# A change to a kernel

A Trainium2 kernel in raw Bass. Each change is traced through the code before it is run; then its result is given, and at the end why.

## The inputs

From the reference program:

~~~python
D_MODEL = 2048
BATCH = 1
SEQ = 256
DEPTH = 1
N_MEM = 256
MLA_HEADS = 16
QK_NOPE_DIM = 128
QK_ROPE_DIM = 64
V_HEAD_DIM = 128
KV_LORA_RANK = 512
QK_HEAD_DIM = QK_NOPE_DIM + QK_ROPE_DIM
SOFTMAX_SCALE = QK_HEAD_DIM ** -0.5
ROPE_THETA = 10000.0
Q_BLOCK = 128
LRU_WIDTH = D_MODEL
LRU_BLOCKS = 16
LRU_BLOCK_DIM = LRU_WIDTH // LRU_BLOCKS
LRU_CONV_WIDTH = 4
LRU_C = 8.0
X_HEADS = 4
X_HEAD_DIM = 128
D_FF = 5632
FFN_CONV_WIDTH = 3
EPS = 1e-6
Q_COLS = MLA_HEADS * QK_HEAD_DIM
IN_SIZES = (Q_COLS, KV_LORA_RANK, QK_ROPE_DIM, LRU_WIDTH, LRU_WIDTH, D_MODEL, D_MODEL)
IN_COLS = sum(IN_SIZES)
IN_SPLIT_IDX = tuple(int(v) for v in np.cumsum(IN_SIZES)[:-1])
kernel_name = "hybrid_mla_rglru_gated_merge_layer"
~~~

The reference program's inputs, by name, type and shape:

~~~text
x: float32 [1, 256, 2048]
mem: float32 [1, 256, 2048]
positions: int32 [1, 256]
g_pre_mix: float32 [1, 2048]
g_post_mix: float32 [1, 2048]
w_in: float32 [1, 2048, 11840]
g_ckv: float32 [1, 512]
w_ukv: float32 [1, 512, 4096]
w_o_mla: float32 [1, 2048, 2048]
w_conv_lru: float32 [1, 4, 2048]
b_conv_lru: float32 [1, 2048]
w_rg: float32 [1, 16, 128, 128]
b_rg: float32 [1, 16, 128]
w_ig: float32 [1, 16, 128, 128]
b_ig: float32 [1, 16, 128]
lru_lambda: float32 [1, 2048]
w_o_lru: float32 [1, 2048, 2048]
w_out: float32 [1, 2048, 2048]
g_pre_x: float32 [1, 2048]
g_post_x: float32 [1, 2048]
g_mem: float32 [1, 2048]
w_cq: float32 [1, 2048, 512]
w_ck: float32 [1, 2048, 512]
w_cv: float32 [1, 2048, 512]
w_co: float32 [1, 512, 2048]
g_pre_ffn: float32 [1, 2048]
g_post_ffn: float32 [1, 2048]
w_up: float32 [1, 2048, 11264]
w_fconv: float32 [1, 3, 11264]
b_fconv: float32 [1, 11264]
w_down: float32 [1, 5632, 2048]
~~~

## The kernel

This version passes the check below. Parts that the changes do not touch are left out, as marked.

~~~python
from contextlib import ExitStack
import concourse.bass as bass
from concourse import mybir
F32 = mybir.dt.float32
F32R = mybir.dt.float32r
I32 = mybir.dt.int32
ALU = mybir.AluOpType
ACT = mybir.ActivationFunctionType
AX = mybir.AxisListType.X
P = 128
D = 2048
T = 256
# ... lines 13 to 16 left out
RT = RANK // P
# ... lines 18 to 20 left out
GROUPS = [(0, 16), (16, 16), (32, 12)]
EPS = 1e-6
SLOTS = 4
LEAD = 2
# ... lines 25 to 37 left out
MAGIC = 12582912.0
PI = 3.141592653589793
SCALE = QH ** -0.5
# ... lines 41 to 52 stand in the diff
        self.g0 = after.g_end if after else 0
        self.x0 = after.x_end if after else 0
        self.used, self.done, g = [], [], 0
        for e in ends:
            self.done += [g + j + 1 for j in range(e)]
            g += max(e, 1)
            self.used.append(g)
        self.steps, self.tiles = g, sum(ends)
        self.p_end = self.p0 + self.n * trips
# ... lines 62 to 68 stand in the diff
        return i * self.tiles + self.t0 + j
    def x(self, i, j):
        return i * self.tiles + self.x0 + j
# ... lines 72 to 78 stand in the diff
    def mark(self, ins):
        ins.then_inc(self.sem, 1)
        self.n += 1
        return ins
    def now(self):
        return self.off + self.n
    def wait(self):
        self.eng.wait_ge(self.sem, self.now())
    def link(self, ins):
        self.mark(ins)
        self.wait()
# ... lines 90 to 96 left out
PH_OL = Phase(PH_LRU, 4, [0, 0, 0, 2] * 2, crosses=False)
PH_WO = Phase(PH_OL, 4, [0] * 4)
PH_CK = Phase(PH_WO, 1, [0, 2, 0, 2])
PH_CQ = Phase(PH_CK, 1, [0, 2, 0, 2])
PH_CV = Phase(PH_CQ, 1, [0, 2, 0, 2])
PH_CO = Phase(PH_CV, 1, [0] * 4)
# ... lines 103 to 109 stand in the diff
    def w3(ap):
        return ap.rearrange("(k p) c -> p k c", p=P)
    w_in, w_ukv, w_om, w_ol, w_out = (w3(a[n][0]) for n in ("w_in", "w_ukv", "w_o_mla", "w_o_lru", "w_out"))
    w_ck, w_cv, w_cq, w_co = (w3(a[n][0]) for n in ("w_ck", "w_cv", "w_cq", "w_co"))
    w_up, w_dn = w3(a["w_up"][0]), w3(a["w_down"][0])
# ... lines 115 to 120 left out
    with ExitStack() as ctx:
        def sb(name, shape, dt=F32):
            return ctx.enter_context(nc.sbuf_tensor(name, shape, dt))
        def sem(name):
            return ctx.enter_context(nc.semaphore(name))
        raw = sb("raw", [P, SLOTS, 2048])
# ... lines 127 to 133 stand in the diff
        par = sb("par", [P, 6 * P])
        ident = sb("ident", [P, P])
# ... lines 136 to 138 left out
        cur = sb("cur", [P, 512])
# ... lines 140 to 142 left out
        ps = ctx.enter_context(nc.psum_tensor("ps", [P, 8, 512], F32))
        g_x, big_b = cols_in[:, 0:KT], cols_in[:, KT:KT + KT * T].rearrange("p (k t) -> p k t", k=KT)
        def s(c, n=1):
            return scr[:, c * T:(c + n) * T]
        a_tok = big_a[:, :, :].rearrange("p (m k) t -> p m (k t)", m=2)
# ... lines 148 to 153 stand in the diff
        ckv_tok = scr[:, 0:4 * T].rearrange("p (m d) -> p m d", m=2)
        ckv_junk = [s(8, 2), s(10, 2)]
        ckv_diag, x_diag = ([cur[:, n * P:(n + 1) * P] for n in at] for at in ((0, 1), (2, 3)))
# ... lines 157 to 173 left out
        junk, junk3 = ([scr[:, n * T:(n + 2) * T] for n in at] for at in ((0, 2), (12, 14)))
        diag = [mask[:, m * P:(m + 1) * P] for m in range(2)]
        x3_junk = scr[:, 0:2048]
        CQ = [big_b[:, j, :] for j in range(XH)]
# ... lines 178 to 183 stand in the diff
        dve_self, pool_self = sem("dve_self"), sem("pool_self")
        x_in = [sem(f"x_in{n}") for n in range(len(X_GROUPS))]
        x_rows_in = [sem(f"x_rows_in{m}") for m in range(2)]
        par_in, pos_in, gate_w_in, mem_in, x2_in = (
            sem(n) for n in ("par_in", "pos_in", "gate_w_in", "mem_in", "x2_in"))
        out_stored = sem("out_stored")
        consts_made, mask_made = sem("consts_made"), sem("mask_made")
# ... lines 191 to 213 left out
        g_mix_in, wo_mm, wo_sq, wo_gain = (sem(n) for n in ("g_mix_in", "wo_mm", "wo_sq", "wo_gain"))
        x2_out, x2_sq, x2_scale, x2_turned, x2_hi, x2_lo = (
            sem(n) for n in ("x2_out", "x2_sq", "x2_scale", "x2_turned", "x2_hi", "x2_lo"))
        g_x_in, co_mm, co_sq, co_gain, diag_made = (sem(n) for n in ("g_x_in", "co_mm", "co_sq", "co_gain", "diag_made"))
        x3_turned, x3_hi, x3_lo, x3_sq, x3_half, co_part, rr_mm = (
            sem(n) for n in ("x3_turned", "x3_hi", "x3_lo", "x3_sq", "x3_half", "co_part", "rr_mm"))
        x3_out = [sem(f"x3_out{m}") for m in range(2)]
# ... lines 221 to 226 stand in the diff
            if n % 4 == 3:
                eng.wait_ge(gemm_step, PH_WO.g0 + 8 * (n // 4 + 1))
            else:
                eng.wait_ge(wo_mm, 3 * (n // 4) + n % 4 + 1)
        def co_ready(eng, n):
            if n == 7:
                eng.wait_ge(gemm_step, PH_CO.g_end)
            else:
                eng.wait_ge(co_mm, n + 1)
        def wo_cols(n):
            return n // 2 % 2, slice((n // 4) * 1024 + (n % 2) * 512, (n // 4) * 1024 + (n % 2 + 1) * 512)
# ... lines 238 to 243 stand in the diff
            eng.dma_start(cols_in[:, cols], a["x_cols"][:, cols]).then_inc(x_in[n], 16)
        def load_rows(eng, m):
            eng.dma_start(a_tok[:, m, :], x_tok[:, m, :]).then_inc(x_rows_in[m], 16)
        def load_half(eng, c, k):
            eng.dma_start(raw[:, c, k * half:(k + 1) * half], w_in[:, 2 * c + k, OFF_CKV:OFF_LX]).then_inc(
                landed[c] if k else first_in[c], 16)
        def xst(h, n):
            at = 64 + 8 * h + 2 * n
# ... lines 252 to 254 left out
        def piece_size(ph, i, c):
# ... lines 256 to 259 left out
            last = isinstance(i, int) and i == ph.trips - 1
# ... lines 261 to 263 left out
        block = ctx.enter_context(nc.Block())
        def rounds(eng, ph, body, first_apart=False, last_apart=False):
            first, n = int(first_apart), ph.trips - last_apart
            if first_apart:
                body(0)
            if n - first == 1:
                body(first)
            else:
                with eng.Fori(first, n) as i:
                    body(i)
            if last_apart:
                body(ph.trips - 1)
        @block.sync
        def _(sp):
            def piece(ph, i, c, k, cols, src):
                if not isinstance(i, int) or ph.p(i, c) >= SLOTS:
                    sp.wait_ge(lo_done, ph.p(i, c) - SLOTS + 1)
                slot = (ph.p0 + c) % SLOTS
                dst = raw[:, slot, 0:k * cols].rearrange("p (k c) -> p k c", k=k)
                sp.dma_start(dst, src).then_inc(landed[slot], 16)
# ... lines 284 to 286 left out
            def plain(ph, w, base=0):
# ... lines 288 to 347 left out
            for p in range(16):
                k, c0 = 2 * (p % 8), (p // 8) * 1024
# ... lines 350 to 355 left out
            for (f0, fn), up, dn in zip(GROUPS, PH_UP, PH_DN):
                def up_cols(i):
                    for c in range(4):
                        wide(up, i, c, w_up, i * T + f0 * P + (0 if c < 2 else DFF))
                rounds(sp, up, up_cols)
# ... lines 361 to 367 stand in the diff
                sp.wait_ge(fin_out, count)
                sp.dma_start(out_tok[:, m, cols], out_sb[:, m, cols]).then_inc(out_stored, 16)
            for b in range(4):
                store(0, quarter(b), b + 1)
            for b in range(1, 4):
                store(1, quarter(b), 4 + b)
            sp.wait_ge(out_stored, 16 * 9)
        @block.tensor
        def _(pe):
# ... lines 377 to 387 left out
            def arrive(ph, i, c):
                pe.wait_ge(lo_done, ph.p(i, c) + 1)
# ... lines 390 to 445 left out
            def rows_mm(bank, src, k, m, c, cols, first, last):
                for t, (part, low) in enumerate(TERMS):
                    mm = pe.matmul(ps[:, bank, :], src[:, k, low * T + m * P:low * T + (m + 1) * P], wsp[:, c, part, cols],
                                   start=(first and t == 0), stop=(last and t == 2))
                return mm
# ... lines 451 to 472 left out
            for c in range(8):
                slot = c % SLOTS
                wv = [wsp[:, slot, part, 0:2 * half].rearrange("p (k c) -> p k c", k=2) for part in range(2)]
                for k in range(2):
                    x = hsp[:, 2 * c + k, :]
                    first, last = (c, k) == (0, 0), (c, k) == (7, 1)
# ... lines 479 to 503 left out
            def q_piece(ph, i, c, halfway=None):
                arrive(ph, i, c)
                for n, j in enumerate(Q_ORDER):
# ... lines 507 to 510 left out
                    def lhs(part, k):
                        w = wsp[:, c % SLOTS, part, 0:8 * QH].rearrange("p (k c) -> p k c", k=4)
                        return w[:, k, j * P:(j + 1) * P]
# ... lines 514 to 639 left out
            def o_lru(i):
                last = isinstance(i, int) and i == PH_OL.trips - 1
# ... lines 642 to 651 left out
            for p in range(16):
# ... lines 653 to 655 left out
                pair = (2 * (p % 8), 2 * (p % 8) + 1)
                for m, k in [(m, k) for m in range(2) for k in pair] if p == 0 else [(m, k) for k in pair for m in range(2)]:
                    if p == 0 and k == 0:
                        pe.wait_ge(tile_out, PH_OL.t_end - 2 + 2 * m)
                    for b in range(2):
                        at = (k % 2) * 1024 + b * 512
# ... lines 662 to 703 left out
            for c in range(4):
                arrive(PH_CV, 0, c)
                u, h = c // 2, c % 2
                for m in range(2):
                    if h == 0:
                        claim(PH_CV, 0, 2 * u + m)
                    def rhs(k, two):
                        both = wsp[:, c, :, :].rearrange("p h (k c) -> p h k c", k=8)
# ... lines 712 to 736 left out
            def turn_x3(m, ks):
                for k in ks:
# ... lines 739 to 744 left out
                    bank, n = X3_AT[k]
                    at = n * T + m * P
# ... lines 747 to 765 left out
            keep_warm(3)
            turn_x3(1, range(4))
# ... lines 768 to 774 stand in the diff
                            turn_x3(1, range(4, 8))
                        if k in (6, 10):
                            for m in range(2):
                                turn_x3(m, range(k + 2, k + 6))
                        pe.wait_ge(x3_lo, k + 1)
                    def rr_sum():
                        pe.wait_ge(diag_made, 2)
                        for m in range(2):
                            mm = pe.matmul(ps[:, 4, m * P:(m + 1) * P], ones[:, :], diag[m], start=True, stop=True)
                        mm.then_inc(rr_mm, 1)
                    if first:
                        high_first(up, 0)
                    for c in range(2):
                        wide_piece(up, i, c, asp, x3_ready if first else None, paced=first, skip=2 if first and c == 0 else 0)
                    wide_piece(up, i, 2, asp)
                    if first:
                        rr_sum()
                    wide_piece(up, i, 3, asp)
                if n == 0:
                    up_round(0, first=True)
                    with pe.Fori(1, up.trips) as i:
# ... lines 796 to 805 stand in the diff
                    pe.wait_ge(hid_lo, f0 + k + 1)
                    for m in (1, 0):
                        if k == 0 and m == 0:
                            pe.wait_ge(tile_out, up.t_end)
                        for b in range(4):
# ... lines 811 to 817 stand in the diff
                    for b in range(4):
                        for c in cs:
# ... lines 820 to 850 stand in the diff
                act.wait_ge(var_ready, n)
                act.activation(out_, in_, ACT.Sqrt, scale=scale).then_inc(root_ready, 1)
            def hi(ph, i, c):
                p0 = ph.p0 + c
                if isinstance(i, int) and ph.p(i, c) >= PIECES:
                    return
                if c >= SLOTS and c - SLOTS < ph.n:
                    act.wait_ge(gemm_step, ph.g(i, ph.used[c - SLOTS]))
                elif isinstance(i, int) and i and ph.n == SLOTS:
                    act.wait_ge(gemm_step, ph.g(i - 1, ph.used[c]))
                elif not isinstance(i, int) or ph.g(i, 0) > 0:
                    act.wait_ge(gemm_step, ph.g(i, 0))
                act.wait_ge(landed[p0 % SLOTS], ph.landed(i, c))
                n = piece_size(ph, i, c)
                act.activation(wsp[:, p0 % SLOTS, 0, 0:n], raw[:, p0 % SLOTS, 0:n], ACT.Copy).then_inc(hi_done, 1)
            def cross(ph, i, j, slot=None, bank=None, scaled=None, scale=1.0):
                slot = j % 4 if slot is None else slot
                bank = j % 4 if bank is None else bank
# ... lines 869 to 1051 left out
            def o_lru(i):
                first, last = (isinstance(i, int) and i == n for n in (0, PH_OL.trips - 1))
# ... lines 1054 to 1178 left out
            for m in range(2):
                for b in range(4):
# ... lines 1181 to 1184 left out
                    if m and b < 3:
# ... lines 1186 to 1189 left out
                        at = 19 if b == 1 else 9
# ... lines 1191 to 1196 left out
            act.activation(nst[:, 2, 11:12], nst[:, 2, 7:8], ACT.Sqrt, scale=1.0 / D, bias=nst[:, 2, 9:10]).then_inc(root_ready, 1)
            x3_high(range(8))
            hi(PH_UP[0], 0, 2)
            x3_high(range(8, 12))
            hi(PH_UP[0], 0, 3)
# ... lines 1202 to 1209 stand in the diff
                            m = i * 2 + f0 + e + v * FT
# ... lines 1211 to 1218 stand in the diff
                    pair(0)
                    if first:
                        root2(8, 3, slice(0, 2))
                        hi(up, i, 4)
                        hi(up, i, 5)
                    bias(0)
                    if not first:
                        hi(up, i, 4)
                    for e in range(2):
                        act.wait_ge(up_conv, i * 4 + 2 * f0 + e + 1)
                        act.activation(UC[e], UC[e], ACT.Gelu_apprx_tanh).then_inc(gelu_done, 1)
                    if not first:
                        hi(up, i, 5)
                    pair(1)
                    bias(1)
                    for e in range(2):
# ... lines 1235 to 1257 stand in the diff
            def y_rest(b):
                act.wait_ge(fin_sq, 5 + b)
                if b:
                    act.wait_ge(y_part, b)
# ... lines 1262 to 1268 stand in the diff
            y_square(1, LAST[0], 47)
            y_rest(3)
# ... lines 1271 to 1274 left out
            act.activation(st[:, 5:6], st[:, 48:49], ACT.Sqrt, scale=1.0 / D, bias=st[:, 51:52]).then_inc(root_ready, 1)
# ... lines 1276 to 1284 left out
        def _(dve):
            own = Tally(dve, dve_self)
            def lo(ph, i, c):
                p0 = ph.p0 + c
                if isinstance(i, int) and ph.p(i, c) >= PIECES:
                    return
                dve.wait_ge(hi_done, ph.p(i, c) + 1)
                n, slot = piece_size(ph, i, c), p0 % SLOTS
                dve.tensor_tensor(wsp[:, slot, 1, 0:n], raw[:, slot, 0:n], wsp[:, slot, 0, 0:n].bitcast(F32),
                                  ALU.subtract).then_inc(lo_done, 1)
            def add(ph, i, j, dst, slot=None, bank=None):
                slot = j % 4 if slot is None else slot
                bank = j % 4 if bank is None else bank
# ... lines 1298 to 1306 left out
            def newton(v, root_, r0, r):
# ... lines 1308 to 1311 left out
                ins = dve.tensor_tensor(r, r, r0, ALU.mult)
# ... lines 1313 to 1411 left out
            def q_out(ph, i):
                low, high = slice(0, 64), slice(64, P)
                moves = {1: [(low, QRAW, low), (high, QN[1], low)],
                         2: [(low, QN[1], high), (high, QRAW, high)]}
                for n, b in enumerate(Q_ORDER):
                    dve.wait_ge(cross_done, ph.x(i, n) + 1)
                    if b == 0:
                        ins = dve.tensor_tensor(QN[0], ps[:, b, 0:T], cr[:, n, :], ALU.add)
                    else:
                        for src, dst, to in moves[b]:
                            ins = dve.tensor_tensor(dst[to, :], ps[src, b, 0:T], cr[src, n, :], ALU.add)
# ... lines 1423 to 1527 left out
            def lru(i):
# ... lines 1529 to 1538 left out
                for d in (1, 2, 3):
                    for e in range(2):
                        dve.wait_ge(dve_self, own.now() - 1 + (e if d == 3 else 0))
                        ins = dve.scalar_tensor_tensor(out=XC[e][:, d:T], in0=XR[e][:, 0:T - d],
# ... lines 1543 to 1762 left out
            for part in range(2):
                cols = slice(part * 1024, part * 1024 + 1024)
                dve.wait_ge(hi_done, PH_UP[0].p(0, 2) + 1)
                ins = dve.tensor_tensor(wsp[:, 2, 1, cols], raw[:, 2, cols], wsp[:, 2, 0, cols].bitcast(F32), ALU.subtract)
                if part:
# ... lines 1768 to 1776 stand in the diff
                    def unit(v):
                        for e in range(2):
                            dve.wait_ge(tile_out, up.t(i, 2 * v + e) + 1)
                            dve.tensor_tensor(UR[2 * v + e], cr[:, 2 * v + e, :], RR, ALU.mult).then_inc(up_ready, 1)
                        for e in range(2):
                            m = i * 2 + f0 + e + v * FT
                            dve.wait_ge(up_bias, i * 4 + 2 * f0 + 2 * v + e + 1)
                            buf, src = UC[2 * v + e], UR[2 * v + e]
                            own.mark(dve.scalar_tensor_tensor(out=buf[:, 1:T], in0=src[:, 0:T - 1], scalar=col(W_F + P, m),
                                                              in1=buf[:, 1:T], op0=ALU.mult, op1=ALU.add))
                        for e in range(2):
                            m = i * 2 + f0 + e + v * FT
                            dve.wait_ge(dve_self, own.now() - 1 + e)
                            buf, src = UC[2 * v + e], UR[2 * v + e]
                            dve.scalar_tensor_tensor(out=buf[:, 2:T], in0=src[:, 0:T - 2], scalar=col(W_F, m),
# ... lines 1792 to 1797 stand in the diff
                        dve.wait_ge(x3_sq, 2)
                        dve.tensor_scalar(v, v, 1.0 / D, EPS, ALU.mult, ALU.add).then_inc(var_ready, 1)
# ... lines 1800 to 1817 left out
                    for e in range(2):
                        dve.wait_ge(hid_hi, i * 2 + f0 + e + 1)
                        m = hsp[:, bass.ds(i * 2 + e, 1), :].rearrange("p a t -> p (a t)")
# ... lines 1821 to 1858 stand in the diff
                else:
                    ins.then_inc(done, 1)
# ... lines 1861 to 1881 left out
            dn_y(0, 3)
            gain(0, 2)
# ... lines 1884 to 1889 stand in the diff
            fin(0, quarter(0))
            fin(0, quarter(1))
            dn_y(1, 1)
            gain(1, 1)
            fin(0, quarter(2))
# ... lines 1895 to 1901 stand in the diff
            own.mark(dve.tensor_tensor(y[1], y[1], ps[:, 7, T:2 * T], ALU.add))
            dve.wait_ge(y_half, 1)
            own.mark(dve.tensor_tensor(yg[:, 1, LAST[0]], y[0], g_row[:, LAST[0]], ALU.mult))
            dve.wait_ge(dn_done, n_dn + 9)
# ... lines 1906 to 1921 left out
        def _(pool):
# ... lines 1923 to 1951 left out
            n0 = own.n
# ... lines 1953 to 1957 left out
            def lru(i):
# ... lines 1959 to 1968 left out
                    pool.tensor_tensor(SQT[e], SQT[e], IG[e], ALU.mult).then_inc(lru_a, 1)
                assert own.n == n0 + 6
# ... lines 1971 to 1977 stand in the diff
                        pool.wait_ge(gelu_done, done + 1)
                        pool.wait_ge(up_conv, i * 4 + 2 * f0 + 2 + e + 1)
# ... lines 1980 to 1986 stand in the diff
          (W_CONV, "w_conv_lru"), (B_RG, "b_rg"), (B_IG, "b_ig"), (LAM, "lru_lambda"), (G_CKV, "g_ckv"), (B_F, "b_fconv")]
def kernel(**inputs):
# ... lines 1989 to 1996 left out
    for at, name in TABLES:
# ... lines 1998 to 2015 left out
~~~

## The check

Each version is built for the chip and then run in the instruction-level simulator with its race detector on. The run must end, and the outputs must be finite and agree with the reference within bounds. A version can fail by a data race, a semaphore race, a deadlock, NaN or inf, wrong values, a read of memory that it has not written, or a refusal by the build. The simulator fills memory that was never written with NaN and refuses most reads of bytes that still belong to an earlier tile. The race detector takes semaphore waits and drains, with what follows from them, as order. Queue order serves between TensorE's matmuls and transposes, except in the row-tile case below; on another engine it does not order a compute instruction's write after an earlier compute instruction's read, whatever the distance. It also counts as data races, when nothing orders them, two engines on one PSUM bank and 32-partition quadrant, reads included; two matmuls from different row tiles of one tiling mode into one bank and quadrant; and two Pool instructions in which different Q7 cores both read or both write the same 16 partitions, the cores being counted from each operand's start partition. A wait on an engine's compute instruction covers its earlier compute instructions. Most reads of SBUF or PSUM bytes last written under another tensor's name are refused, padding included.

## Change 1, to the kernel above

~~~diff
--- before.py
+++ after.py
@@ -41,12 +41,14 @@
 TERMS = [(0, 0), (1, 0), (0, 1)]
 XSCALE = 128 ** -0.5
 Q_ORDER = [1, 2, 0]
+DN_HALF = [("plain", 0), ("plain", 2), ("first", 1), ("made", 1), ("first", 3), ("made", 3),
+           ("plain", 4), ("first", 5), ("made", 5), ("first", 7), ("made", 7), ("plain", 6)]
 NEG = -1e30
 G_PRE_MIX, G_POST_MIX, G_PRE_X, G_POST_X, G_MEM, G_PRE_FFN, G_POST_FFN, B_CONV = range(0, 128, 16)
 W_CONV, B_RG, B_IG, LAM, G_CKV = 128, 192, 208, 224, 240
 W_F, B_F = 256, 640
 class Phase:
-    def __init__(self, after, trips, ends, crosses=True):
+    def __init__(self, after, trips, ends, crosses=True, made=()):
         self.trips, self.ends, self.n = trips, ends, len(ends)
         self.p0 = after.p_end if after else 0
         self.t0 = after.t_end if after else 0
@@ -62,7 +64,8 @@
         self.t_end = self.t0 + self.tiles * trips
         self.g_end = self.g0 + self.steps * trips
         self.x_end = self.x0 + (self.tiles * trips if crosses else 0)
-        assert self.n % SLOTS == 0
+        self.made = (after.made if after else []) + [self.p0 + c for c in made]
+        assert self.n % SLOTS == 0 and (not made or trips == 1)
     def p(self, i, c):
         return i * self.n + self.p0 + c
     def t(self, i, j):
@@ -72,7 +75,9 @@
     def g(self, i, off):
         return i * self.steps + self.g0 + off
     def landed(self, i, c):
-        return i * (16 * self.n // SLOTS) + 16 * ((self.p0 + c) // SLOTS + 1)
+        at = self.p0 + c
+        skipped = sum(q < at and q % SLOTS == at % SLOTS for q in self.made)
+        return i * (16 * self.n // SLOTS) + 16 * (at // SLOTS + 1 - skipped)
 class Tally:
     def __init__(self, eng, sem):
         self.eng, self.sem, self.n, self.off = eng, sem, 0, 0
@@ -103,7 +108,10 @@
 PH_UP, PH_DN, _last = [], [], PH_CO
 for _first, _count in GROUPS:
     PH_UP.append(Phase(_last, _count // 2, [0, 2, 0, 2]))
-    PH_DN.append(Phase(PH_UP[-1], _count // 4, [0] * 4))
+    if _count % 16 == 0:
+        PH_DN.append(Phase(PH_UP[-1], 1, [0] * 24, made=[c for c in range(24) if DN_HALF[c % 12][0] == "made"]))
+    else:
+        PH_DN.append(Phase(PH_UP[-1], _count // 4, [0] * 4))
     _last = PH_DN[-1]
 PIECES = _last.p_end
 def build(nc, a, out):
@@ -127,7 +135,9 @@
         wsp = sb("wsp", [P, SLOTS, 2, 2048], F32R)
         hsp = sb("hsp", [P, KT, 2 * T], F32R)
         asp = sb("asp", [P, KT, 2 * T], F32R)
+        big_a_at = nc.sbuf_base
         big_a = sb("big_a", [P, KT, T])
+        forms = nc.alloc_sbuf_tensor_at("forms", [P, 4, 4, 2, P], F32R, offset=big_a_at)
         cols_in = sb("cols_in", [P, KT + KT * T])
         scr = sb("scr", [P, 4096])
         cr = sb("cr", [P, 4, T])
@@ -148,6 +158,7 @@
         b_tok = big_b[:, :, :].rearrange("p (m k) t -> p m (k t)", m=2)
         out_sb = raw[:, 0:2, :]
         x3_tok, y_tok = a_tok, b_tok
+        x3_kept = nc.dram_tensor("x3_kept", (P, 2, D), F32, kind="Internal").ap()
         g_row, sq_junk = raw[:, 2, :], raw[:, 3, :]
         LAST = [slice(D - 512 + h * T, D - 512 + (h + 1) * T) for h in range(2)]
         yg = scr[:, :].rearrange("p (m d) -> p m d", m=2)
@@ -178,6 +189,9 @@
         XP = [big_b[:, n:n + 2, :] for n in (4, 6, 8, 10)]
         UR, UC = [s(0), s(1), s(4), s(5)], [s(2), s(3), s(6), s(7)]
         HID = [s(12), s(13)]
+        FORM = s(8, 2)
+        A11, A21, A12, A22 = (scr[:, 12 * T + n * P:12 * T + (n + 1) * P] for n in range(4))
+        Q1_KEPT, V_SUM, W_SUM = s(14, 2), s(8, 2), cur[:, :]
         landed = [sem(f"landed{n}") for n in range(SLOTS)]
         hi_done, lo_done, gemm_step = sem("hi_done"), sem("lo_done"), sem("gemm_step")
         cross_done, tile_out = sem("cross_done"), sem("tile_out")
@@ -221,6 +235,9 @@
         up_ready, up_bias, up_conv, gelu_done, hid_out, hid_hi, hid_lo = (
             sem(n) for n in ("up_ready", "up_bias", "up_conv", "gelu_done", "hid_out", "hid_hi", "hid_lo"))
         dn_done, y_out, g_in = sem("dn_done"), sem("y_out"), sem("g_in")
+        x3_spilled, x3_back = sem("x3_spilled"), sem("x3_back")
+        fm_raw, fm_hi, fm_lo, sums_made, q1_out, dn_out = (
+            sem(n) for n in ("fm_raw", "fm_hi", "fm_lo", "sums_made", "q1_out", "dn_out"))
         fin_sq, fin_out, y_half, y_part, y_gain, fin_scale, fin_diag, fin_mm, fin_first = (
             sem(n) for n in ("fin_sq", "fin_out", "y_half", "y_part", "y_gain", "fin_scale", "fin_diag", "fin_mm", "fin_first"))
         def wo_ready(eng, n):
@@ -238,6 +255,10 @@
         def quarter(b):
             return slice(b * 512, (b + 1) * 512)
         half = RANK + ROPE
+        def dn_sums(n, c):
+            return 8 * n + 4 * (c // 12) + [e for e in DN_HALF if e[0] == "made"].index(DN_HALF[c % 12])
+        def dn_plain_bank(h, m, b):
+            return 4 * h + 2 * m + b
         def load_cols(eng, n):
             k, count = X_GROUPS[n]
             cols = slice(KT + k * T if n else 0, KT + (k + count) * T)
@@ -361,7 +382,14 @@
                 def dn_rows(i):
                     for c in range(4):
                         piece(dn, i, c, 1, D, w_dn[:, bass.ds(i * 4 + f0 + c, 1), :])
-                rounds(sp, dn, dn_rows)
+                if fn == 16:
+                    for c in range(24):
+                        kind, pair = DN_HALF[c % 12]
+                        if kind != "made":
+                            k, c0 = f0 + 2 * pair, (c // 12) * 1024
+                            piece(dn, 0, c, 2, 1024, w_dn[:, k:k + 2, c0:c0 + 1024])
+                else:
+                    rounds(sp, dn, dn_rows)
             sp.wait_ge(lo_done, PIECES)
             sp.dma_start(g_row, a["g_post_ffn"].to_broadcast([P, D])).then_inc(g_in, 16)
             def store(m, cols, count):
@@ -768,7 +796,7 @@
             for n, ((f0, fn), up, dn) in enumerate(zip(GROUPS, PH_UP, PH_DN)):
                 enter(up, [0, 1, 2, 3])
                 if n:
-                    pe.wait_ge(y_out, 8 * n - 4)
+                    pe.wait_ge(dn_out, 16 * n - 4)
                 def up_round(i, first=False):
                     def x3_ready(k):
                         if k == 2:
@@ -796,10 +824,70 @@
                         up_round(i)
                 else:
                     rounds(pe, up, up_round)
+                def form_mm(bank, lhs, slot, block, first, last):
+                    for t, (part, low) in enumerate(TERMS):
+                        mm = pe.matmul(ps[:, bank, :], lhs(low), wsp[:, slot, part, quarter(block)],
+                                       start=(first and t == 0), stop=(last and t == 2))
+                    return mm
+                def dn_half(h):
+                    q1, q6, q7, q5 = (4 * (1 - h) + b for b in range(4))
+                    def x_mm(c, k, m, b, first=False, last=False):
+                        at = (k % 2) * 1024 + b * 512
+                        return rows_mm(dn_plain_bank(h, m, b), hsp, k, m, c % SLOTS, slice(at, at + 512), first, last)
+                    def block(k, m):
+                        return lambda low: hsp[:, k, low * T + m * P:low * T + (m + 1) * P]
+                    def form(pair, f):
+                        return lambda low: forms[:, pair // 2, f, low, :]
+                    for at in range(12):
+                        kind, pair = DN_HALF[at]
+                        c, k0, k1 = 12 * h + at, 2 * pair, 2 * pair + 1
+                        slot = c % SLOTS
+                        arrive(dn, 0, c)
+                        if kind == "plain":
+                            pe.wait_ge(hid_lo, f0 + k1 + 1)
+                        if at == 0 and h == 1:
+                            pe.wait_ge(dn_out, 16 * n + 4)
+                        if kind == "first":
+                            pe.wait_ge(hid_lo, f0 + k1 + 1)
+                            pe.wait_ge(fm_lo, 4 * n + pair // 2 + 1)
+                        if at == 2 and 2 * n + h:
+                            pe.wait_ge(dn_out, 16 * n + 8 * h)
+                        if kind == "plain" and at == 0:
+                            for m in range(2):
+                                if h == 0:
+                                    pe.wait_ge(tile_out, up.t_end - 2 + 2 * m)
+                                for k in (k0, k1):
+                                    for b in range(2):
+                                        mm = x_mm(c, k, m, b, first=(k == k0))
+                        elif kind == "plain" and at == 11:
+                            for m in range(2):
+                                for b in range(2):
+                                    for k in (k0, k1):
+                                        mm = x_mm(c, k, m, b, last=(k == k1))
+                                    if (m, b) != (1, 1):
+                                        mm.then_inc(dn_done, 1)
+                        elif kind == "plain":
+                            for k in (k0, k1):
+                                for m in range(2):
+                                    for b in range(2):
+                                        mm = x_mm(c, k, m, b)
+                        elif kind == "first":
+                            form_mm(q1, block(k0, 0), slot, 1, at == 2, at == 9)
+                            form_mm(dn_plain_bank(h, 0, 1), block(k1, 0), slot, 3, False, False)
+                            mm = form_mm(dn_plain_bank(h, 0, 0), form(pair, 3), slot, 2, False, False)
+                        else:
+                            form_mm(q5, form(pair, 1), slot, 0, at == 3, at == 10)
+                            form_mm(q7, form(pair, 0), slot, 1, at == 3, at == 10)
+                            form_mm(q6, form(pair, 2), slot, 2, at == 3, at == 10)
+                            mm = form_mm(dn_plain_bank(h, 1, 1), block(k1, 1), slot, 3, False, False)
+                        mm.then_inc(gemm_step, 1)
+                if fn == 16:
+                    dn_half(0)
+                    dn_half(1)
+                    continue
                 def dn_mm(c, k, m, b, first, last):
                     return rows_mm(4 * m + b, hsp, k, m, c, quarter(b), first, last)
-                if n:
-                    pe.wait_ge(y_out, 8 * n)
+                pe.wait_ge(dn_out, 16 * n)
                 for k in range(fn - 4):
                     i, c = k // 4, k % 4
                     arrive(dn, i, c)
@@ -811,7 +899,7 @@
                             mm = dn_mm(c, k, m, b, k == 0, False)
                     mm.then_inc(gemm_step, 1)
                 i, last_ks = dn.trips - 1, range(fn - 4, fn)
-                for cs in ((0,), (1,), (2,), (3,)) if n < len(GROUPS) - 1 else ((0,), (1,), (2, 3)):
+                for cs in ((0,), (1,), (2, 3)):
                     for c in cs:
                         arrive(dn, i, c)
                         pe.wait_ge(hid_lo, f0 + last_ks[c] + 1)
@@ -820,31 +908,24 @@
                             mm = dn_mm(c, last_ks[c], 0, b, False, c == 3)
                         if c == 3:
                             mm.then_inc(dn_done, 1)
-                if n < len(GROUPS) - 1:
+                for b in range(3):
                     for c, k in enumerate(last_ks):
-                        for b in range(4):
-                            mm = dn_mm(c, k, 1, b, False, c == 3)
-                            if c == 3 and b < 3:
-                                mm.then_inc(dn_done, 1)
-                        mm.then_inc(gemm_step, 1)
-                else:
-                    for b in range(3):
-                        for c, k in enumerate(last_ks):
-                            mm = dn_mm(c, k, 1, b, False, c == 3)
-                        mm.then_inc(dn_done, 1)
-                    for h in range(2):
-                        if h:
-                            pe.wait_ge(y_out, 8 * n + 1)
-                        for c, k in enumerate(last_ks):
-                            for t, (part, low) in enumerate(TERMS):
-                                mm = pe.matmul(ps[:, 0 if h else 7, 0:T], hsp[:, k, low * T + P:low * T + 2 * P], wsp[:, c, part, LAST[h]],
-                                               start=(h == 1 and c == 0 and t == 0), stop=(c == 3 and t == 2))
-                        mm.then_inc(dn_done, 1)
-                    pe.wait_ge(y_out, 8 * n + 2)
-                    pe.matmul(ps[:, 1, 0:T], ident[:, :], x3_tok[:, 1, 0:T], start=True, stop=False)
-                    pe.wait_ge(y_gain, 1)
-                    pe.wait_ge(fin_diag, 1)
-                    pe.matmul(ps[:, 1, 0:T], diag[0], yg[:, 1, 0:T], start=False, stop=True).then_inc(fin_mm, 1)
+                        mm = dn_mm(c, k, 1, b, False, c == 3)
+                    mm.then_inc(dn_done, 1)
+                for h in range(2):
+                    if h:
+                        pe.wait_ge(y_out, 1)
+                    for c, k in enumerate(last_ks):
+                        for t, (part, low) in enumerate(TERMS):
+                            mm = pe.matmul(ps[:, 0 if h else 7, 0:T], hsp[:, k, low * T + P:low * T + 2 * P], wsp[:, c, part, LAST[h]],
+                                           start=(h == 1 and c == 0 and t == 0), stop=(c == 3 and t == 2))
+                    mm.then_inc(dn_done, 1)
+                pe.wait_ge(x3_back, 16)
+                pe.wait_ge(y_out, 2)
+                pe.matmul(ps[:, 1, 0:T], ident[:, :], x3_tok[:, 1, 0:T], start=True, stop=False)
+                pe.wait_ge(y_gain, 1)
+                pe.wait_ge(fin_diag, 1)
+                pe.matmul(ps[:, 1, 0:T], diag[0], yg[:, 1, 0:T], start=False, stop=True).then_inc(fin_mm, 1)
         @block.scalar
         def _(act):
             def root(n, out_, in_, scale=1.0):
@@ -1202,8 +1283,12 @@
             x3_high(range(12, KT))
             x3_square(0)
             x3_square(1)
+            def form_high(n, pair):
+                act.wait_ge(fm_raw, pair + (4 * n + 1))
+                act.activation(forms[:, bass.ds(pair, 1), :, 0, :].rearrange("p a f t -> p (a f) t"),
+                               FORM.rearrange("p (f t) -> p f t", f=4), ACT.Copy).then_inc(fm_hi, 1)
             for n, ((f0, fn), up, dn) in enumerate(zip(GROUPS, PH_UP, PH_DN)):
-                def up_round(i, first=False):
+                def up_round(i, first=False, formed=None):
                     def bias(v):
                         for e in range(2):
                             act.wait_ge(up_ready, i * 4 + 2 * f0 + 2 * v + e + 1)
@@ -1211,8 +1296,10 @@
                             act.activation(UC[2 * v + e], UR[2 * v + e], ACT.Identity, scale=col(W_F + 2 * P, m),
                                            bias=col(B_F, m)).then_inc(up_bias, 1)
                     if not first:
-                        for c in (2, 3):
-                            hi(up, i, c)
+                        hi(up, i, 2)
+                        if formed is not None:
+                            form_high(n, formed)
+                        hi(up, i, 3)
                     def pair(v):
                         for j in (2 * v, 2 * v + 1):
                             cross(up, i, j, scaled=None if first else i * 4 + 2 * f0 + j - 3)
@@ -1235,23 +1322,60 @@
                         act.wait_ge(hid_out, i * 2 + f0 + e + 1)
                         act.activation(hsp[:, bass.ds(i * 2 + e, 1), 0:T].rearrange("p a t -> p (a t)"), HID[e],
                                        ACT.Copy).then_inc(hid_hi, 1)
-                if n == 0:
-                    up_round(0, first=True)
-                    with act.Fori(1, up.trips) as i:
-                        up_round(i)
+                if fn == 16:
+                    up_round(0, first=(n == 0))
+                    if n == 0:
+                        act.wait_ge(x3_sq, 2)
+                        act.dma_start(x3_kept, a_tok).then_inc(x3_spilled, 16)
+                    up_round(1)
+                    if n == 0:
+                        act.wait_ge(x3_spilled, 16)
+                    with act.Fori(1, up.trips // 2) as r:
+                        up_round(r * 2, formed=r - 1)
+                        up_round(r * 2 + 1)
                 else:
+                    act.wait_ge(gemm_step, PH_DN[1].g_end)
+                    act.dma_start(a_tok, x3_kept).then_inc(x3_back, 16)
                     rounds(act, up, up_round)
+                def made_high(c):
+                    slot = (dn.p0 + c) % SLOTS
+                    act.wait_ge(gemm_step, dn.g(0, dn.used[c - SLOTS]))
+                    act.wait_ge(sums_made, dn_sums(n, c) + 1)
+                    act.activation(wsp[:, slot, 0, :], raw[:, slot, :], ACT.Copy).then_inc(hi_done, 1)
+                def first_high(c):
+                    slot = (dn.p0 + c) % SLOTS
+                    act.wait_ge(gemm_step, dn.g(0, dn.used[c - SLOTS]) if c >= SLOTS else dn.g0)
+                    act.wait_ge(landed[slot], dn.landed(0, c))
+                    act.activation(wsp[:, slot, 0, 512:2048], raw[:, slot, 512:2048], ACT.Copy).then_inc(hi_done, 1)
+                def q1_keep(h):
+                    act.wait_ge(gemm_step, dn.g(0, dn.used[12 * h + 10]))
+                    if h:
+                        act.wait_ge(dn_out, 16 * n + 8)
+                    kept = y_tok[:, 0, 1024 * h + 512:1024 * h + 1024] if n == 0 else Q1_KEPT
+                    act.activation(kept, ps[:, 4 * (1 - h), :], ACT.Copy).then_inc(q1_out, 1)
                 def dn_round(i):
                     for c in range(4):
                         hi(dn, i, c + LEAD)
-                rounds(act, dn, dn_round, last_apart=(n == len(GROUPS) - 1))
+                if fn == 16:
+                    form_high(n, 3)
+                    for c in range(LEAD, 24 + LEAD):
+                        kind = "plain" if c >= 24 else DN_HALF[c % 12][0]
+                        if kind == "plain":
+                            hi(dn, 0, c)
+                        elif kind == "first":
+                            first_high(c)
+                        else:
+                            made_high(c)
+                        if c in (13, 25):
+                            q1_keep(c // 24)
+                else:
+                    rounds(act, dn, dn_round, last_apart=True)
             act.wait_ge(lo_done, PIECES)
             act.activation(st[:, 95:96], ones[:, 0:1], ACT.Sqrt)
             def y_square(m, cols, at):
                 act.activation(sq_junk[:, cols], y_tok[:, m, cols], ACT.Square, accum_out=st[:, at:at + 1]).then_inc(fin_sq, 1)
-            y0 = 8 * (len(GROUPS) - 1)
             for b in range(4):
-                act.wait_ge(y_out, y0 + b + 1)
+                act.wait_ge(y_out, b + 1)
                 y_square(0, quarter(b), 40 + b)
             root(9, st[:, 4:5], st[:, 2:3])
             rest = [eps[:, :], st[:, 49:50], st[:, 54:55], st[:, 55:56], st[:, 51:52]]
@@ -1262,7 +1386,7 @@
                 act.activation(rest[b + 1], st[:, 44 + b:45 + b], ACT.Identity, scale=1.0 / D, bias=rest[b]).then_inc(
                     var_ready if b == 3 else y_part, 1)
             for b in range(3):
-                act.wait_ge(y_out, y0 + 4 + b + 1)
+                act.wait_ge(y_out, 4 + b + 1)
                 y_square(1, quarter(b), 44 + b)
                 y_rest(b)
             act.wait_ge(y_half, 1)
@@ -1768,9 +1892,14 @@
                     ins.then_inc(lo_done, 1)
                 else:
                     x3_low(range(12, KT))
+            def form_low(n, pair):
+                dve.wait_ge(fm_hi, pair + (4 * n + 1))
+                f = forms[:, bass.ds(pair, 1), :, :, :].rearrange("p a f h t -> p (a f) h t")
+                dve.tensor_tensor(f[:, :, 1, :], FORM.rearrange("p (f t) -> p f t", f=4), f[:, :, 0, :].bitcast(F32),
+                                  ALU.subtract).then_inc(fm_lo, 1)
             for n, ((f0, fn), up, dn) in enumerate(zip(GROUPS, PH_UP, PH_DN)):
                 n0 = own.n
-                def up_round(i, first=False):
+                def up_round(i, first=False, formed=None):
                     def sums(v):
                         for j in (2 * v, 2 * v + 1):
                             add(up, i, j, cr[:, j, :]).then_inc(tile_out, 1)
@@ -1792,6 +1921,8 @@
                                                      in1=buf[:, 2:T], op0=ALU.mult, op1=ALU.add).then_inc(up_conv, 1)
                     if not first:
                         lo(up, i, 2)
+                    if formed is not None:
+                        form_low(n, formed)
                     lo(up, i, 3)
                     if first:
                         v = nst[:, 3, 8:10]
@@ -1821,38 +1952,103 @@
                         dve.tensor_tensor(m[:, T:2 * T], HID[e], m[:, 0:T].bitcast(F32), ALU.subtract).then_inc(hid_lo, 1)
                     assert own.n == base[0] + 4
                 base = [own.n]
-                if n == 0:
-                    up_round(0, first=True)
-                    with dve.Fori(1, up.trips) as i:
-                        up_round(i)
+                if fn == 16:
+                    up_round(0, first=(n == 0))
+                    up_round(1)
+                    with dve.Fori(1, up.trips // 2) as r:
+                        up_round(r * 2, formed=r - 1)
+                        up_round(r * 2 + 1)
                 else:
                     rounds(dve, up, up_round)
                 own.n, own.off = base[0] + 4 * up.trips, 0
+                def raw_blocks(c, at, count=1):
+                    return raw[:, (dn.p0 + c) % SLOTS, at * 512:(at + count) * 512]
+                def sums_two(c):
+                    dve.wait_ge(landed[(dn.p0 + c) % SLOTS], dn.landed(0, c))
+                    b12 = raw_blocks(c, 0).rearrange("p (a t) -> p a t", a=1).to_broadcast([P, 2, 512])
+                    own.mark(dve.tensor_tensor(raw_blocks(c + 1, 0, 2).rearrange("p (a t) -> p a t", a=2), b12,
+                                               raw_blocks(c, 1, 2).rearrange("p (a t) -> p a t", a=2), ALU.add))
+                def sums_rest(c):
+                    own.wait()
+                    own.link(dve.tensor_tensor(raw_blocks(c + 1, 2), raw_blocks(c + 1, 0), raw_blocks(c, 2), ALU.add))
+                    dve.tensor_tensor(raw_blocks(c + 1, 3), raw_blocks(c + 1, 2), raw_blocks(c, 3), ALU.add).then_inc(sums_made, 1)
+                def first_low(c):
+                    slot = (dn.p0 + c) % SLOTS
+                    dve.wait_ge(hi_done, dn.p(0, c) + 1)
+                    dve.tensor_tensor(wsp[:, slot, 1, 512:2048], raw[:, slot, 512:2048], wsp[:, slot, 0, 512:2048].bitcast(F32),
+                                      ALU.subtract).then_inc(lo_done, 1)
+                def y_at(h, m, b):
+                    return y_tok[:, m, 1024 * h + 512 * b:1024 * h + 512 * b + 512]
+                def products_out(h):
+                    _, q6, q7, q5 = (ps[:, 4 * (1 - h) + b, :] for b in range(4))
+                    done = 16 * n + 8 * h
+                    dve.wait_ge(gemm_step, dn.g(0, dn.used[12 * h + 10]))
+                    dve.wait_ge(q1_out, 2 * n + h + 1)
+                    if n == 0:
+                        v, w, q1 = V_SUM, y_at(h, 1, 1), y_at(h, 0, 1)
+                    else:
+                        v, w, q1 = V_SUM, W_SUM, Q1_KEPT
+                    dve.tensor_tensor(v, q1, q6, ALU.add).then_inc(dn_out, 1)
+                    if n:
+                        own.mark(dve.tensor_tensor(y_at(h, 0, 1), y_at(h, 0, 1), q1, ALU.add))
+                    dve.wait_ge(dn_out, done + 1)
+                    dve.tensor_tensor(w, v, q7, ALU.add).then_inc(dn_out, 1)
+                    if n == 0:
+                        dve.tensor_tensor(y_at(h, 0, 0), q5, v, ALU.subtract).then_inc(dn_out, 1)
+                        dve.wait_ge(dn_out, done + 2)
+                        dve.tensor_tensor(y_at(h, 1, 0), q5, w, ALU.subtract).then_inc(dn_out, 1)
+                    else:
+                        for m in range(2):
+                            dve.tensor_tensor(y_at(h, m, 0), y_at(h, m, 0), q5, ALU.add).then_inc(dn_out, 1)
+                        own.mark(dve.tensor_tensor(y_at(h, 1, 1), y_at(h, 1, 1), w, ALU.add))
+                        for m, sub in enumerate((v, w)):
+                            dve.wait_ge(dn_out, done + 3 + m)
+                            own.mark(dve.tensor_tensor(y_at(h, m, 0), y_at(h, m, 0), sub, ALU.subtract))
+                def plain_out(h):
+                    dve.wait_ge(dn_out, 16 * n + 8 * h + 4)
+                    if n:
+                        own.wait()
+                    for at, (m, b) in enumerate([(0, 0), (0, 1), (1, 0), (1, 1)]):
+                        if at == 3:
+                            dve.wait_ge(gemm_step, dn.g(0, dn.used[12 * h + 11]))
+                        else:
+                            dve.wait_ge(dn_done, 6 * n + 3 * h + at + 1)
+                        y = y_at(h, m, b)
+                        dve.tensor_tensor(y, y, ps[:, dn_plain_bank(h, m, b), :], ALU.add).then_inc(dn_out, 1)
+                if fn == 16:
+                    form_low(n, 3)
+                    for c in range(LEAD, 24 + LEAD):
+                        kinds = ["plain" if at >= 24 else DN_HALF[at % 12][0] for at in range(c, c + 2)]
+                        if c == LEAD:
+                            sums_two(c)
+                            sums_rest(c)
+                        if kinds[1] == "first":
+                            sums_two(c + 1)
+                        if c == 15:
+                            plain_out(0)
+                        if kinds[0] == "first":
+                            first_low(c)
+                        else:
+                            lo(dn, 0, c)
+                        if kinds[1] == "first":
+                            sums_rest(c + 1)
+                        if c in (13, 25):
+                            products_out(c // 24)
+                        if c == 25:
+                            plain_out(1)
+                    continue
                 def dn_y(m, b):
-                    if n < len(GROUPS) - 1 and (m, b) == (1, 3):
-                        dve.wait_ge(gemm_step, dn.g_end)
-                    else:
-                        dve.wait_ge(dn_done, 7 * n + 4 * m + b + 1)
+                    dve.wait_ge(dn_done, 6 * n + 4 * m + b + 1)
                     y, src = y_tok[:, m, b * 512:(b + 1) * 512], ps[:, 4 * m + b, :]
-                    if n == 0:
-                        dve.tensor_copy(y, src).then_inc(y_out, 1)
-                    else:
-                        dve.tensor_tensor(y, y, src, ALU.add).then_inc(y_out, 1)
+                    dve.tensor_tensor(y, y, src, ALU.add).then_inc(y_out, 1)
                 with dve.Fori(0, dn.trips - 1) as i:
                     for c in range(4):
                         lo(dn, i, c + LEAD)
                 lo(dn, dn.trips - 1, 2)
                 lo(dn, dn.trips - 1, 3)
-                if n < len(GROUPS) - 1:
-                    for b in range(4):
-                        dn_y(0, b)
-                    lo(dn, dn.trips - 1, 4)
-                    lo(dn, dn.trips - 1, 5)
-                    for b in range(4):
-                        dn_y(1, b)
             def gain(m, b, done=None):
                 cols = quarter(b)
-                dve.wait_ge(y_out, 8 * (len(GROUPS) - 1) + 4 * m + b + 1)
+                dve.wait_ge(y_out, 4 * m + b + 1)
                 ins = dve.tensor_tensor(yg[:, m, cols], y_tok[:, m, cols], g_row[:, cols], ALU.mult)
                 if done is None:
                     own.mark(ins)
@@ -1884,6 +2080,7 @@
             y_norm(c1(52), c1(50))
             gain(0, 3)
             dve.wait_ge(root_ready, 9)
+            dve.wait_ge(x3_back, 16)
             own.link(scale_rows(c1(52), c1(4), c1(6), c1(8), c1(26)))
             dn_y(1, 0)
             gain(1, 0, y_gain)
@@ -1895,7 +2092,7 @@
             fin(0, quarter(3))
             dn_y(1, 2)
             gain(1, 2)
-            y0, n_dn = 8 * (len(GROUPS) - 1), 7 * (len(GROUPS) - 1)
+            n_dn = 6 * (len(GROUPS) - 1)
             dve.wait_ge(dn_done, n_dn + 8)
             y = [y_tok[:, 1, LAST[h]] for h in range(2)]
             dve.tensor_tensor(y[0], y[0], ps[:, 7, 0:T], ALU.add).then_inc(y_half, 1)
@@ -1971,7 +2168,18 @@
             rounds(pool, PH_LRU, lru, first_apart=True)
             y_mult(PH_LRU.trips - 1)
             own.n, own.off = n0 + 6 * PH_LRU.trips, 0
-            for (f0, fn), up in zip(GROUPS, PH_UP):
+            def form_sums(n, pair):
+                pool.wait_ge(hid_out, pair * 4 + 16 * n + 4)
+                if not isinstance(pair, int) or 4 * n + pair:
+                    pool.wait_ge(fm_lo, pair + 4 * n)
+                f7_f5, f6, f3 = (FORM[:, a * P:b * P] for a, b in ((0, 2), (2, 3), (3, 4)))
+                both = scr[:, 12 * T:14 * T].rearrange("p (e t) -> p e t", e=2)
+                own.link(pool.tensor_tensor(f7_f5.rearrange("p (e t) -> p e t", e=2), both[:, 0, :].rearrange("p (e t) -> p e t", e=2),
+                                            both[:, :, P:2 * P], ALU.subtract))
+                own.link(pool.tensor_tensor(f6, FORM[:, P:2 * P], A11, ALU.subtract))
+                pool.tensor_tensor(f3, f6, A12, ALU.add).then_inc(fm_raw, 1)
+            n0 = own.n
+            for n, ((f0, fn), up) in enumerate(zip(GROUPS, PH_UP)):
                 def up_round(i):
                     for e in range(2):
                         done = i * 2 + f0 + e
@@ -1980,7 +2188,17 @@
                         if not isinstance(i, int) or f0:
                             pool.wait_ge(hid_lo, i * 2 + f0)
                         pool.tensor_tensor(HID[e], UC[e], UC[2 + e], ALU.mult).then_inc(hid_out, 1)
-                rounds(pool, up, up_round, first_apart=(f0 == 0))
+                def up_pair(r):
+                    own.n, own.off = n0 + 8 * n, r * 2
+                    up_round(r * 2)
+                    up_round(r * 2 + 1)
+                    form_sums(n, r)
+                if fn == 16:
+                    up_pair(0)
+                    with pool.Fori(1, up.trips // 2) as r:
+                        up_pair(r)
+                else:
+                    rounds(pool, up, up_round)
 NAMES = ["x", "mem", "g_post_mix", "w_in", "w_ukv", "w_o_mla", "w_rg", "w_ig", "w_o_lru", "w_out",
          "g_post_x", "w_cq", "w_ck", "w_cv", "w_co", "g_post_ffn", "w_up", "w_down"]
 TABLES = [(G_PRE_MIX, "g_pre_mix"), (G_PRE_X, "g_pre_x"), (G_MEM, "g_mem"), (G_PRE_FFN, "g_pre_ffn"), (B_CONV, "b_conv_lru"),
~~~

### Trace

1. The hunks, in order.
   - `DN_HALF`; `Phase(made=...)`: `landed` skips made pieces; `PH_DN` for the 16-row groups becomes 24 pieces.
   - `forms` overlays `big_a`; `x3_kept` in DRAM; `FORM`, `A11`.., `Q1_KEPT`, `V_SUM`, `W_SUM` in `scr`/`cur`.
   - Semaphores `x3_spilled`, `x3_back`, `fm_*`, `sums_made`, `q1_out`, `dn_out`.
   - SP loads only non-made pieces.
   - PE: `dn_half` over eight PSUM banks; the tail is kept for the last group.
   - ACT: `form_high`, spill and reload, `made_high`, `first_high`, `q1_keep`.
   - DVE: `form_low`, `sums_two`/`sums_rest` into `raw`, `first_low`, `products_out`, `plain_out`.
   - Pool: `form_sums`, `up_pair`; counts of `y_out` and `dn_done` are rebased.

2. Is the algebra right? A loaded piece holds B11, B12, B21, B22 in its four 512-column blocks. `sums_two` makes B11+B12 and B11+B21; `sums_rest` adds B21, then B22. `form_sums` gives f7 = A11-A21, f5 = A21-A22, f6 = f5-A11, f3 = f6+A12.
   C11 = q5 - (q1+q6) + f3·B21 reduces to A11B11+A12B21. C12 = q1 + A12B22. C22 = q1+q6+q7 + A22·(sum of all B) reduces to A21B12+A22B22. C21 = q5 - w reduces to A21B11+A22B21. The values are right.

3. Do the PSUM banks collide? Half 0 uses plain banks 0..3 and products 4..7; half 1 swaps them. At c=12 PE waits `dn_out` 16n+4, when `products_out(0)` has read 5..7, and ACT's read of q1 is ordered by `q1_out`. At c=14 it waits 16n+8, when `plain_out(0)` has read 0..3. The next group's up phase waits 16n-4, after `products_out(1)`. With 8 increments per half, the counts agree.

4. Does `forms` on top of `big_a` break a read? The spill waits `x3_sq` 2, and ACT waits `x3_spilled` 16 before the first `form_high`. PE reads `forms` only after `fm_lo`. The reload waits `PH_DN[1].g_end` and rewrites all 4096 columns under the `big_a` name. PE and DVE each wait `x3_back` 16 before reading. Sizes: 4·4·2·128 = 4096 = 16·256. The overlay closes.

5. Can Pool overwrite `FORM` while `V_SUM` shares its columns? In group 1 Pool has already waited on an `up_conv` increment by DVE that follows `products_out` of group 0, which covers the earlier DVE reads. Within a group `fm_lo` guards it.

6. Do the landed counts match? For slot 3, c=3 is made and c=7 is loaded; `skipped` counts c=3, so the c=7 wait needs that very DMA. They match.

7. Who orders the new writes into `raw`? A made piece has no DMA; DVE writes slot (c+1)%4 in `sums_two(c)`. That slot was last read by piece c-3, by ACT (hi) and by DVE (lo). The only wait inside `sums_two(c)` is `dve.wait_ge(landed[...], dn.landed(0, c))`. The DMA for c had waited `lo_done` at `ph.p(i, c) - SLOTS + 1`, which guarantees lo of piece c-4 and not of c-3. The ACT reader is covered, since DVE waited `hi_done` before lo(c-3). Is the DVE reader covered?

8. By hand, for each early trip.
   - `sums_two(2)` writes slot 3, last read by the up phase's lo of piece 3; later `cross_done` waits come through PE's `arrive`. Ordered.
   - `sums_two(4)` writes slot 1, read by lo(1). `sums_rest(2)` ran in between, and its `own.wait()` is on an instruction after lo(1). Ordered.
   - `sums_two(7)`, issued at loop c=6, writes slot 0, columns 0:1024. `first_low(4)` read slot 0, columns 512:2048, at loop c=4.

9. The waits DVE makes between `first_low(4)` and `sums_two(7)`: at loop c=5, `kinds` is made, plain, so only `lo(dn, 0, 5)` runs, with its wait on `hi_done`. `made_high(5)` behind that waits `used[1]` = g0+2 and the `sums_made` of `sums_rest(4)`, both before `first_low(4)`. At c=6 `sums_two(7)` comes before `lo(dn, 0, 6)`, and its landed wait reaches lo_done p0+4, that is pieces 0 to 3. No `dve_self` wait falls in this window. PE's consumption of piece 4 is first waited on by ACT's `made_high(8)`, later still.
   So columns 512:1024 of slot 0 are read by one DVE instruction and written by a later one with no semaphore between.

10. Does queue order serve? Under the check's rule it does not order a write after an earlier read on DVE, whatever the distance. The Trainium skill states a drain between Vector operations as a start-to-start gap and says it is not a data-visibility fence. No explicit drain stands here either.

11. The other trips. `sums_two(9)` writes slot 2, read by lo(6); the `own.link` in `sums_rest(7)` follows lo(6), so it is ordered. `sums_two(14)`, at loop c=13, writes slot 3, read by lo(11); the landed wait for 14 covers only lo(10), and loop c=12 issues just `lo(12)`, whose `hi_done` leads back to `used[8]`. The same gap appears again. Both repeat in group 1.

12. Any deadlock? At c=15 `plain_out(0)` waits for PE's piece 11, whose lo is long done. `q1_keep(0)` waits g0+11, reachable because lo and hi through 13 precede it. DMA 16 waits lo(12). No cycle appears.

13. Weighing: algebra, banks, overlay and counts close, and no printed operand is plainly illegal. The write of `sums_two(7)` over columns that `first_low(4)` reads is unordered on every schedule by the detector's rule, with `sums_two(14)` against lo(11) as a second case. The forecast is a data race in `raw` during the first down phase; lines left out of the DVE block lie outside this printed loop.

Verdict before the run: it fails with a data race (chance of passing: 17 in 100).

### Result

The version deadlocked.

~~~text
DeadlockException: Deadlock detected!
simulate(): machine quiescent with 41 timeline(s) still parked — deadlock:
  core 0 I-10732: parked on SemWait { wait: SyncWait { sync_type: semaphore, id: 104, ant_name: Some("hi_done"), wait_mode: sem_ge_imm, wait_value: Some(212), wait_reg: None }, receive_overhead_ns: 7 }
  core 0 I-11947: parked on SemWait { wait: SyncWait { sync_type: semaphore, id: 221, ant_name: Some("gelu_done"), wait_mode: sem_ge_imm, wait_value: Some(17), wait_reg: None }, receive_overhead_ns: 8 }
  core 0 I-460: parked on SemWait { wait: SyncWait { sync_type: semaphore, id: 105, ant_name: Some("lo_done"), wait_mode: sem_ge_imm, wait_value: Some(212), wait_reg: None }, receive_overhead_ns: 0 }
[cut]
~~~

## Trying a fix

The first parked wait is `hi_done` at 212, the lo of piece 211. The count likely gives `PH_DN[0].p0` = 208 (some phases are left out), so this is c=3, the first made piece. In `made_high(3)`, `c - SLOTS` is -1, so `dn.used[-1]` is 24 and ACT waits for the end of the down phase. PE needs piece 3 first. `lo_done` 212 fits SP before piece 7 or PE at piece 3; `gelu_done` 17 fits Pool in group 1. Step 12 missed this. The repair needs the wait that `first_high` has: `dn.g0` when c is below `SLOTS`. Steps 8, 9 and 11 hold: `sums_two(7)` and `sums_two(14)` overwrite `raw` unordered after DVE reads. A wait on `lo_done` for piece c-3 closes both.

~~~diff
--- before.py
+++ after.py
@@ -1340,5 +1340,5 @@
                 def made_high(c):
                     slot = (dn.p0 + c) % SLOTS
-                    act.wait_ge(gemm_step, dn.g(0, dn.used[c - SLOTS]))
+                    act.wait_ge(gemm_step, dn.g(0, dn.used[c - SLOTS]) if c >= SLOTS else dn.g0)
                     act.wait_ge(sums_made, dn_sums(n, c) + 1)
                     act.activation(wsp[:, slot, 0, :], raw[:, slot, :], ACT.Copy).then_inc(hi_done, 1)
@@ -1965,4 +1965,5 @@
                     return raw[:, (dn.p0 + c) % SLOTS, at * 512:(at + count) * 512]
                 def sums_two(c):
+                    dve.wait_ge(lo_done, dn.p(0, c) - 2)
                     dve.wait_ge(landed[(dn.p0 + c) % SLOTS], dn.landed(0, c))
                     b12 = raw_blocks(c, 0).rearrange("p (a t) -> p a t", a=1).to_broadcast([P, 2, 512])
~~~

With `dn.g0`, piece 3 waits only for the up phase, whose matmuls were the last readers of its `wsp` slot. The count `dn.p(0, c) - 2` equals piece c-3 plus one; that lo is issued before every `sums_two(c)`, so the new wait cannot park DVE. No storage is added. The down phase runs for the first time, so a hidden race in `products_out`, `cur` or the reload of `a_tok` is the remaining risk; the printed waits there close when recounted. Chance of passing: 77 in 100.

The patched version failed with a data race.

~~~text
RaceCondition: Single-core race (core 0)
READ(cur) without proper synchronization with prior op WRITE(cur) which is DVE instruction #1311, but this READ is only synchronized with DVE instructions through #1309.
Prior Instruction I-11374 : DVE TensorTensor wait:S[dn_out]>=17 out=[dt.float32@cur_set:[[512, 128], [1, 512]]] in=[dt.float32@scr_set+2048:[[4096, 128], [1, 512]], dt.float32@ps_set+3072:[[4096, 128], [1, 512]]] op=AluOpType.add  update:S[dn_out]++1
Current Instruction I-11377 : DVE TensorTensor out=[dt.float32@cols_in_set+2576:[[4112, 128], [1, 512]]] in=[dt.float32@cols_in_set+2576:[[4112, 128], [1, 512]], dt.float32@cur_set:[[512, 128], [1, 512]]] op=AluOpType.add  update:S[dve_self]++1
~~~

### A second try, on top of the first

The first fault is gone: the run passes the piece 3 deadlock and gets through group 0. A second fault that the deadlock hid now shows. I-11374 is `tensor_tensor(w, v, q7)` of `products_out(0)` in group 1: it waits `dn_out` 17, which is `done + 1` with n=1, and writes `W_SUM`, that is `cur`. I-11377 adds `w` to `y_at(0, 1, 1)`; its offset 2576 is 16 + 2048 + 512. Between them DVE issues only the two `q5` additions, and no wait reaches the write of `w`, whose increment makes `dn_out` 18. The change's `else` branch lacks the `done + 2` wait that its n == 0 branch has before reading `w`. The later subtractions wait `done + 3` and `done + 4`, and `plain_out` waits on both semaphores, so only this read needs it.

~~~diff
--- before.py
+++ after.py
@@ -2002,4 +2002,5 @@
                         for m in range(2):
                             dve.tensor_tensor(y_at(h, m, 0), y_at(h, m, 0), q5, ALU.add).then_inc(dn_out, 1)
+                        dve.wait_ge(dn_out, done + 2)
                         own.mark(dve.tensor_tensor(y_at(h, 1, 1), y_at(h, 1, 1), w, ALU.add))
                         for m, sub in enumerate((v, w)):
~~~

The sum `v` makes `done + 1` and `w` makes `done + 2`, both issued before the new wait, so the read of `cur` is ordered and DVE cannot park there. The wait serves both halves of group 1, and no count or space changes. Group 1's second half and group 2 have not run yet: the reload of `a_tok`, the rebased `y_out` and `dn_done` counts and the left-out tail lines could still hold a fault. Recounting the printed ones finds none. Chance of passing: 80 in 100.

The patched version passed the check.

The passing run bears out the `dn.g0` guard and the `done + 2` wait and shows no further fault; it was not run on a chip. The patch cures the faults and gives up no part of the change. The `lo_done` wait in `sums_two` was not tested alone, so the race it closes is unproven; at `sums_two(2)`, `sums_two(4)` and `sums_two(9)` it repeats order that stands. The first try's "the printed waits there close when recounted" was false: the read of `w` lacked one.

## Why change 1 failed

A wait on a count that can be reached only after an increment which the waiter makes later never ends; this follows from the code. Before the change the down pieces went through `hi`, which indexes `used` with `c - SLOTS` only when `c >= SLOTS`. A chip would hang as well (not run), as the Trainium skill on hangs says of unsatisfiable semaphore waits.

The second fault has its own rule: under the check a Vector read after a Vector write needs a wait that reaches the write or an explicit drain in between, and two additions in between do not serve. The Trainium skill on VectorE says that the drain does not make a read right after the write safe, and that in its measurements one Vector operation in between removed the stale read. Two stand between here, so a chip might not show this fault; the wait gives the order without relying on that. Before the change `dn_y` copied PSUM into `y_tok` in group 0 and added PSUM to that sum in the later groups, with no intermediate such as `w`.

The trace in hindsight. Step 12 went wrong: "No cycle appears". It tested `plain_out(0)`, `q1_keep(0)` and one DMA wait, and took for granted that the pieces before them pass. Step 9 evaluated `made_high(5)` as `used[1]` but never put in c=3, though step 6 names c=3 as made. Setting `dn.used[c - SLOTS]` beside `first_high`'s `if c >= SLOTS else dn.g0` shows the missing guard.

The race in steps 7 to 11 comes later than the hang, so the failing version did not reach it, and no run tested it without the new wait. The reading of the code in steps 8, 9 and 11 holds. Step 11 leaves out a third case: `sums_two(19)` writes slot 0 after `first_low(16)` read it, with the same gap as at c=7, and the new wait covers it too. In the patched version `dn.p(0, c) - 2` gives p0+5 at c=7, which covers piece 4, and p0+12 at c=14, which covers piece 11.

No step visited the second group's read of `w` in `products_out`. Comparing the two branches there would have shown it: where n is 0, `done + 2` stands before `w` is read, and the `else` branch read `w` without it.

To carry over. When a pipelined loop gains a new kind of piece, evaluate its slot-reuse wait at the first piece of that kind: an index such as `used[c - SLOTS]` with c below `SLOTS` silently picks an entry counted from the end of the list and can wait on the phase's own end. Then check in each branch that a wait which reaches the write of every intermediate stands before its first read.
